# A change to a kernel

A Trainium2 kernel in Tile. Each change is traced through the code before it is run; then its result is given, and at the end why.

## The inputs

From the reference program:

~~~python
D_MODEL = 1024
BATCH = 1
SEQ = 256
DEPTH = 2
HEAD_DIM = 64
N_Q_HEADS = 8
N_KV_HEADS = 2
GQA_GROUP = N_Q_HEADS // N_KV_HEADS
ATTN_WIDTH = N_Q_HEADS * HEAD_DIM
KV_WIDTH = N_KV_HEADS * HEAD_DIM
QKV_COLS = ATTN_WIDTH + 2 * KV_WIDTH
CONV_WIDTH = D_MODEL - ATTN_WIDTH
IN_COLS = QKV_COLS + 3 * CONV_WIDTH
D_FF = 2752
BLOCK = 128
WINDOW = 128
N_BUCKETS = 32
MAX_DISTANCE = 128
GRID_W = 64
ROPE_THETA = 10000.0
SHORT_K = 3
HYENA_EMB = 33
HYENA_FILTER_WIDTH = 64
HYENA_MIN_DECAY = math.log(1e-2) / 0.3
HYENA_MAX_DECAY = math.log(1e-2) / 1.5
EPS = 1e-6
NEG_INF = -1e30
N_EVEN = (DEPTH + 1) // 2
N_ODD = DEPTH // 2
DA_HEADS = 4
DA_HEAD_DIM = 64
DA_WIDTH = DA_HEADS * 2 * DA_HEAD_DIM
CONV_CH = 512
CONV_WIDTH_2 = 31
SB_HEADS = 8
SB_HEAD_DIM = 64
SB_WIDTH = SB_HEADS * SB_HEAD_DIM
N_BRANCH = 3
Q_BLOCK = 128
MAX_POS_OFFSET = 1024
NEG_INF_2 = -1e30
IN_SIZES = (DA_WIDTH, DA_WIDTH, DA_WIDTH, 2 * CONV_CH, SB_WIDTH, SB_WIDTH, SB_WIDTH, N_BRANCH * D_MODEL)
def setup_inputs(seed=0):
    out = dict(first_inputs(seed))
    for name, value in second_inputs(seed + 1).items():
        if name != "x":
            out[name + "_2"] = value
    return out
def setup_inputs(seed=0):
    import zlib
    import numpy as np
    out = dict(_drawn_inputs(seed))
    spreads = {}
    factors = {'a_qk_g': 8.0,
     'a_sink': 8.0,
     'b_conv_b': 5.237,
     'c_qk_g': 8.0,
     'd_conv_b': 2.849,
     'd_f_b1': 3.05,
     'd_f_b2': 3.098,
     'd_f_b3': 3.26,
     'd_f_freq': 4.104,
     'norm_mix_g_2': 6.403,
     'qn_g_2': 8.0,
     'kn_g_2': 8.0,
     'lam_q1_2': 5.177,
     'lam_k1_2': 7.996,
     'lam_q2_2': 4.604,
     'lam_k2_2': 8.0,
     'subln_g_2': 6.625,
     'b_dw_2': 5.596,
     'conv_ln_g_2': 8.0,
     'conv_ln_b_2': 8.0,
     'b_proj_b_2': 6.734}
    for name, (base, spread) in spreads.items():
        noise = np.random.default_rng([zlib.crc32(name.encode()), seed]).standard_normal(out[name].shape)
        drawn = base * np.exp(spread * noise) if base else spread * noise
        out[name] = __import__('jax').numpy.asarray(drawn.astype(out[name].dtype))
    for name, factor in factors.items():
        out[name] = (out[name] * factor).astype(out[name].dtype)
    return out
~~~

## The kernel

This version passes the check below. Parts that the changes do not touch are left out, as marked.

~~~python
import itertools
import math
from contextlib import ExitStack, contextmanager
import numpy as np
import concourse.bass as bass
import concourse.tile as tile
from concourse import mybir
F32 = mybir.dt.float32
F32R = mybir.dt.float32r
BF = mybir.dt.bfloat16
I32 = mybir.dt.int32
AF = mybir.ActivationFunctionType
ALU = mybir.AluOpType
AX = mybir.AxisListType
PSUM = bass.MemoryType.PSUM
DRAM = bass.MemoryType.DRAM
P = 128
S = 256
D = 1024
EPS = 1e-6
NEG = -1e30
NRAW = 4
NHL = 3
OFF = 2000
OFFN = 5000
OFFT = 3000
QUIET = (2, 1)
FRESH = 3
XTRA = {"ffn0": ("b4", 0), "ffn": ("mraw", 0), "ab": ("G", 3), "cd": ("G", 2), "mix2": ("G", 2)}
PACE = {"ffn": 1.4, "mix": 0.5, "mix2": 1.0}
def constants():
# ... lines 32 to 57 left out
    L = S
# ... lines 59 to 70 left out
    ph = th.T / 1.0
# ... lines 72 to 74 left out
class Net:
    def __init__(self, tc, es, I, out):
        self.tc, self.nc, self.I, self.out = tc, tc.nc, I, out
        e = es.enter_context
        self.const = e(tc.tile_pool(name="const", bufs=1))
        self.wp = e(tc.tile_pool(name="wp", bufs=1))
        self.pp = e(tc.tile_pool(name="pp", bufs=1))
        self.ps = e(tc.tile_pool(name="ps", bufs=1, space=PSUM))
        self.dr = e(tc.tile_pool(name="dr", bufs=1, space=DRAM))
        self.fillers = []
        self.md, self.mods, self.mcol, self.mdone = {}, {}, {}, set()
        self.ph, self.bufs, self.late = None, {}, None
# ... lines 87 to 93 left out
        self.ident = self.const.tile([P, P], F32, name="ident")
        nc.sync.dma_start(self.ident, I["c_ident"])
        self.ones = self.const.tile([P, P], F32, name="ones")
        nc.vector.memset(self.ones, 1.0)
        self.x = [self.const.tile([P, D], F32, name=f"x{t}") for t in range(2)]
    @contextmanager
    def phase(self, **bufs):
        with self.tc.tile_pool(name="ph", bufs=1) as p:
            old = self.ph, self.bufs
            self.ph, self.bufs = p, bufs
            self.quiet, self.fresh = QUIET[1], FRESH
            yield
            self.flush()
            self.ph, self.bufs = old
    def open_side(self, **bufs):
        es = ExitStack()
        self.side = es.enter_context(self.tc.tile_pool(name="sd", bufs=1, side="right")), bufs
        return es
    def t(self, tag, shape, dt=F32, name=None):
        name = name or tag
        if tag in self.side[1]:
            return self.side[0].tile(shape, dt, name=name, tag=tag, bufs=self.side[1][tag])
        if isinstance(self.bufs[tag], str):
            tag = self.bufs[tag]
        return self.ph.tile(shape, dt, name=name, tag=tag, bufs=self.bufs[tag])
    def raw(self, shape):
        return self.wp.tile(shape, F32, name="raw", tag="raw", bufs=NRAW)
    def whl(self, tag, shape, dt=F32R):
        return self.wp.tile(shape, dt, name=tag, tag=tag, bufs=NHL)
    def row4(self, tag, shape, dt=F32):
        return self.pp.tile(shape, dt, name=tag, tag=tag, bufs={"hh": 4, "y": 2, "gt": 1, "macc": 1}[tag])
    def sm(self, shape, dt=F32, name="sm"):
        return self.pp.tile(shape, dt, name=name, tag="sm", bufs=28)
    def vt(self, shape, name):
        return self.pp.tile(shape, F32, name=name, tag="v", bufs=2)
    def after(self, ins):
        return self.tc.issue_after(ins.ins if hasattr(ins, "ins") else ins)
    def ns(self, shape, name):
        return self.pp.tile(shape, F32, name=name, tag="ns", bufs=8)
    def psum(self, tag):
        return self.ps.tile([P, 512], F32, name=tag, tag=tag, bufs={"mm": 4, "bg": 2, "tr": 1, "mod": 1}[tag])
    def psum4(self, tag):
        return self.psum(tag).rearrange("p (a b) -> p a b", a=4)
    def fill(self):
        while self.fillers:
            try:
                next(self.fillers[0])
                return
            except StopIteration:
                self.fillers.pop(0)
    def pump(self):
        if self.quiet > 0:
            self.quiet -= 1
            return
        if self.bg is not None:
            next(self.bg, None)
        self.credit += self.pace
        while self.credit >= 1.0:
            self.credit -= 1.0
            self.fill()
    def split_into(self, v, hi, lo, eng=None):
        self.nc.scalar.activation(hi, v, AF.Copy)
        (eng or self.nc.vector).tensor_tensor(lo, v, hi.bitcast(F32), op=ALU.subtract)
    def wsplit(self, raw, shape, rows=P, tag=None):
        if tag:
            hi, lo = (self.t(tag, shape, F32R, name=x) for x in ("whi", "wlo"))
        else:
            hi, lo = self.whl("whi", shape), self.whl("wlo", shape)
        with self.tc.high_priority(offset=OFF), ExitStack() as es:
            if self.wait is not None:
                es.enter_context(self.after(self.wait))
                self.wait = None
            self.split_into(raw, hi[:rows], lo[:rows], self.nc.gpsimd if self.fresh > 0 else None)
            self.fresh -= 1
        return hi, lo
    def mm3(self, acc, a, w, start, stop):
        mm = self.nc.tensor.matmul
        mm(acc, a[0], w[0], start=start, stop=False)
        mm(acc, a[0], w[1], start=False, stop=False)
        mm(acc, a[1], w[0], start=False, stop=stop)
    def rsqrt(self, v, tiles=None):
        nc = self.nc
        sh = list(v.shape)
        h, a, b = tiles or [self.sm(sh, name="rs") for _ in range(3)]
        hi = h.bitcast(I32)
        nc.vector.tensor_single_scalar(hi, v.bitcast(I32), 1, op=ALU.logical_shift_right)
        nc.vector.tensor_scalar(hi, hi, -1.0, float(0x5F3759DF), op0=ALU.mult, op1=ALU.add)
        for it in range(3):
            nc.vector.tensor_tensor(a, h, h, op=ALU.mult)
            nc.vector.scalar_tensor_tensor(b, a, -0.5, v, op0=ALU.mult, op1=ALU.mult)
            nc.vector.scalar_tensor_tensor(h, b, 1.5, h, op0=ALU.add, op1=ALU.mult)
        return h
    def transpose4(self, src, tag="tr", n=4):
        pt = self.psum4(tag)
        for j in range(n):
            self.nc.tensor.transpose(pt[:, j, :], src(j), self.ident)
        return pt
    def cond_cols(self, c, name):
        nc = self.nc
        r = self.sm([P, 8], name="cc")
        nc.sync.dma_start(r, c.rearrange("o (p k) -> (o p) k", k=8))
        t = self.const.tile([P, 8], F32, name=name)
        nc.scalar.activation(t, r, AF.Silu)
        return t
    def mod_unit(self, key, c):
# ... lines 199 to 201 left out
        cs = slice(c * D, c * D + D)
        wv = w.rearrange("(p k) n -> p k n", k=8)
        acc = self.row4("gt" if first and c == 0 else "macc", [P, D])
        def mac(raw, k):
            if k == 0:
                nc.vector.tensor_scalar(acc, raw, cond[:, 0:1], None, op0=ALU.mult)
            else:
                nc.vector.scalar_tensor_tensor(acc, raw, cond[:, k:k + 1], acc, op0=ALU.mult, op1=ALU.add)
# ... lines 210 to 221 left out
        t = self.mcol[key, c] = self.const.tile([P, 8], F32, name=f"mc_{key}_{c}")
        ps = self.psum("mod")
# ... lines 224 to 227 left out
        else:
# ... lines 229 to 232 left out
            if key not in self.md:
                self.md[key] = self.dr.tile([1, len(kinds) * D], F32, name="md_" + key)
# ... lines 235 to 242 left out
    def flush(self):
        f, self.late = self.late, None
        if f is not None:
            f()
    def mod(self, key):
        for c in range(len(self.mods[key][3])):
            yield from self.mod_unit(key, c)
    def ensure(self, key, c):
        while (key, c) not in self.mdone:
            assert self.fillers
            self.fill()
    def param(self, key, shape, src=None):
        t = self.pc[key] = self.const.tile(shape, F32, name="pc_" + "_".join(map(str, key)))
        if src is not None:
            self.nc.sync.dma_start(t, src)
        return t
    def norm_param(self, key, c, src):
        self.param(("g", key, c), [P, 8], src.rearrange("o (p k) -> (o p) k", k=8))
    def params(self):
        nc, I = self.nc, self.I
# ... lines 263 to 309 left out
    def scale_shift(self, key, c):
        self.ensure(key, c + 1)
        sh, sc = self.mcol[key, c], self.mcol[key, c + 1]
        gs, gg = self.pp.tile([P, 8], F32, name="gs", tag="gs", bufs=2), self.pc["g", key, c]
        self.nc.vector.scalar_tensor_tensor(gs, sc, 1.0, gg, op0=ALU.add, op1=ALU.mult)
        return gs, sh
    def gate_row(self, src):
        t = self.row4("gt", [P, D])
        self.nc.sync.dma_start(t, src.to_broadcast([P, D]))
        return t
    def ssq_half(self, t, c, again=False):
        nc = self.nc
        if c == 0 and not again:
            self.yq[t] = (self.row4("y", [P, D]), self.ns([P, 4], "ssq"))
        y, q = self.yq[t]
        cs = slice(c * 512, c * 512 + 512)
        self.sq = nc.scalar.activation(y[:, cs], self.x[t][:, cs], AF.Square, accum_out=q[:, c:c + 1])
        if c == 0:
            nc.vector.tensor_scalar(q[:, 2:3], q[:, 0:1], 1.0 / D, EPS, op0=ALU.mult, op1=ALU.add)
    def norm_rows(self, t):
        nc = self.nc
        y, q = self.yq[t]
        with self.tc.high_priority(offset=OFFN + OFFT * t):
            v = q[:, 3:4]
            nc.vector.scalar_tensor_tensor(v, q[:, 1:2], 1.0 / D, q[:, 2:3], op0=ALU.mult, op1=ALU.add)
            s = self.ns([P, 2], "rn")
            h, a = s[:, 0:1], s[:, 1:2]
            nc.vector.tensor_single_scalar(h.bitcast(I32), v.bitcast(I32), 1, op=ALU.logical_shift_right)
            nc.vector.tensor_scalar(h.bitcast(I32), h.bitcast(I32), -1.0, float(0x5F3759DF), op0=ALU.mult, op1=ALU.add)
            for c in (3.0, 12.0, 768.0):
                nc.vector.scalar_tensor_tensor(a, h, v, h, op0=ALU.mult, op1=ALU.mult)
                nc.vector.scalar_tensor_tensor(h, a, c, h, op0=ALU.subtract, op1=ALU.mult)
            nc.vector.tensor_scalar(y[:, :P], self.ident, h, -1.0 / 8192, op0=ALU.mult, op1=ALU.mult)
        self.yn[t] = y, h
    def normed(self, t):
        if t not in self.yn:
            self.norm_rows(t)
        return self.yn[t]
    def modulated(self, t):
# ... lines 349 to 351 left out
        y, _ = self.normed(t)
        (gs, sh), split = self.nrm
        v = self.vt([P, 8, P], "v")
        if split:
            a = self.row4("hh", [P, 8, P], F32R)
            b = self.row4("hh", [P, 8, P], F32R)
        with self.tc.high_priority(offset=OFFN):
            for g in range(2):
# ... lines 360 to 363 left out
                for j in range(4):
                    k = g * 4 + j
                    if j % 2:
                        nc.scalar.activation(v[:, k, :], pt[:, j, :], AF.Identity, scale=gs[:, k:k + 1], bias=sh[:, k:k + 1])
                    else:
                        nc.vector.tensor_scalar(v[:, k, :], pt[:, j, :], gs[:, k:k + 1], sh[:, k:k + 1],
                                                op0=ALU.mult, op1=ALU.add)
                if split:
# ... lines 372 to 374 left out
    def ahead_norm(self, t):
        if self.nrm is None:
            self.nrm = self.scale_shift(*self.next[0]), self.next[1]
        self.ht[t] = self.modulated(t)
    def begin(self, key, c, split=True):
        if self.nrm is None:
            self.nrm = self.scale_shift(key, c), split
        h = [self.modulated(t) for t in range(2)]
        self.mds, self.nrm = self.nrm[0], None
        if split:
            self.yn = {}
            return lambda k, t: (h[t][0][:, k, :], h[t][1][:, k, :])
        return h
    def load4(self, wv, q, c0, N):
        raw = self.raw([P, 4, N])
        self.nc.sync.dma_start(raw, wv[:, q * 4:q * 4 + 4, c0:c0 + N])
        return raw
    def gemm(self, H, wv, K, c0, N, acc, first=True, last=True):
        nc = self.nc
        for q in range(K // 4):
            raw = self.ahead.pop(0) if self.ahead else self.load4(wv, q, c0, N)
            for h in range(2):
                w = self.wsplit(raw[:, 2 * h:2 * h + 2, :], [P, 2, N])
                for t in range(2):
                    for j in range(2):
                        k = q * 4 + h * 2 + j
                        self.mm3(acc[t][:, :N], H(k, t), (w[0][:, j, :], w[1][:, j, :]),
                                 first and k == 0, last and k == K - 1)
            self.pump()
    def chunk(self, H, wv, c0, N=512, tag="mm"):
        acc = [self.psum(tag) for _ in range(2)]
        self.gemm(H, wv, 8, c0, N, acc)
        return acc
    def resid(self, t, c, acc, gate, mul):
        nc = self.nc
        cs = slice(c * 512, c * 512 + 512)
        tmp = self.t("rt2", [P, 512])
        with self.tc.high_priority(offset=OFFN + OFFT * t):
            nc.vector.scalar_tensor_tensor(tmp, acc, mul, gate[:, cs], op0=ALU.mult, op1=ALU.mult)
            nc.vector.tensor_tensor(self.x[t][:, cs], self.x[t][:, cs], tmp, op=ALU.add)
            self.ssq_half(t, c)
    def last_gemm(self, units, gate, extra, mul=1.0):
        nc = self.nc
        n = len(units)
# ... lines 419 to 431 left out
        for t in range(2):
            for c in range(2):
                for i, w, a in tail:
                    self.mm3(acc[t][c], a(t), w(c), i == 0, i == n - 1)
                self.resid(t, c, acc[t][c], gate, mul)
            if t == 0:
                self.wait = self.sq
# ... lines 439 to 443 left out
        def mk(i):
            def f():
                q, j = divmod(i, 2)
                if j == 0:
                    raw = hold[q] = self.raw([P, 2, D])
                    w(raw, q)
                pn = sizes[i]
                hi, lo = self.wsplit(hold[q][:pn, j, :], [P, D], pn, tag if i >= len(sizes) - extra else None)
                if j == 1:
                    self.pump()
                return lambda c: (hi[:pn, c * 512:c * 512 + 512], lo[:pn, c * 512:c * 512 + 512])
            return f
# ... lines 456 to 476 left out
    def ffn(self, w1, w3, w2, norm, gate_fn, first):
        nc = self.nc
        bufs = dict(b4=3, s1=7, s2=4) if first else dict(mraw=6)
        with self.phase(G=24, sl=4, rt2=2, **bufs):
            H = self.begin(*norm)
# ... lines 482 to 486 left out
            G = {}
            for n in range(6):
                if n < 5:
                    a1 = self.chunk(H, w1v, n * 512)
                    a3 = self.chunk(H, w3v, n * 512)
                    A = [(a1[t], a3[t]) for t in range(2)]
                    N = 512
                else:
# ... lines 495 to 506 left out
                    A = [(acc[t][:, :192], acc[t][:, 192:384]) for t in range(2)]
                    N = 192
# ... lines 509 to 511 left out
            if first:
                for _ in self.bg:
                    pass
                self.bg = None
            gate = gate_fn()
            def load(raw, q):
                if q < 10:
                    nc.sync.dma_start(raw, w2[q * 256:q * 256 + 256].rearrange("(k p) n -> p k n", p=P))
                else:
                    nc.sync.dma_start(raw[:, 0, :], w2[2560:2688])
                    nc.sync.dma_start(raw[:64, 1, :], w2[2688:2752])
            sizes = [P] * 21 + [64]
            XT = XTRA["ffn0" if first else "ffn"]
            def HG(k, t):
                pn = sizes[k]
                h, lo = G[k // 4, t]
                return h[:pn, k % 4, :], lo[:pn, k % 4, :]
            self.last_gemm(self.k_units(load, HG, sizes, *XT), gate, XT[1], 0.5)
    def attn_prep(self, H, wv):
        nc = self.nc
        aq = self.chunk(H, wv, 0)
        akv = self.chunk(H, wv, 512, 256)
        T = []
        ss = self.sm([P, 20], name="ss")
        for t in range(2):
# ... lines 537 to 539 left out
            nc.vector.tensor_copy(q[:, 512:768], akv[t][:, :256])
            sq = self.vt([P, 640], "sq")
            nc.scalar.activation(sq, q[:, :640], AF.Square)
            nc.vector.tensor_reduce(ss[:, t * 10:t * 10 + 10], sq.rearrange("p (h d) -> p h d", d=64),
# ... lines 544 to 552 left out
    def qkT(self, Q, K, gcol):
        nc = self.nc
        qT = self.vt([P, 4, S], "qT")
        kz = [self.t("kz", [P, S], name="kz") for _ in range(2)]
        nc.gpsimd.memset(kz[0], 0.0)
# ... lines 558 to 574 left out
    def attn(self, qT, kz, T, bias=None, sink=None):
# ... lines 576 to 578 left out
        for half in range(2):
            PT = {}
# ... lines 581 to 624 left out
    def padded(self, src, pl, pr):
        nc = self.nc
        o = self.t("pad", [P, 4, pl + S + pr])
        nc.gpsimd.memset(o[:, :, 0:pl], 0.0)
        if pr:
            nc.gpsimd.memset(o[:, :, pl + S:pl + S + pr], 0.0)
        for t in range(2):
            pt = self.transpose4(lambda c: src[t][:, c::4])
            nc.scalar.activation(o[:, :, pl + t * P:pl + t * P + P], pt, AF.Copy)
        return o
    def short_conv(self, u, cw, cb, q):
        nc = self.nc
        o = self.t("B4", [P, 4, S], name="sc")
        for c in range(4):
            i = q * 4 + c
            nc.vector.tensor_scalar(o[:, c, :], u[:, c, 1:257], cw[:, 1, i:i + 1], cb[:, i:i + 1],
                                    op0=ALU.mult, op1=ALU.add)
            for j, a in ((0, 0), (2, 2)):
                nc.vector.scalar_tensor_tensor(o[:, c, :], u[:, c, a:a + S], cw[:, j, i:i + 1], o[:, c, :],
                                               op0=ALU.mult, op1=ALU.add)
        return o
    def chunk_sb(self, H, wv, c0):
        acc = self.chunk(H, wv, c0)
        o = []
        for t in range(2):
            s = self.t("e2", [P, 512], name="csb")
            self.nc.scalar.activation(s, acc[t], AF.Copy)
            o.append(s)
        return o
    def out_proj(self, w, parts, gate, xt):
        nc = self.nc
        wa = [w[0:512].rearrange("(k p) n -> p k n", p=P), w[512:1024].rearrange("(p k) n -> p k n", k=4)]
        def load(raw, q):
            i = 1 - q // 2
            nc.sync.dma_start(raw, wa[i][:, (q % 2) * 2:(q % 2) * 2 + 2, :])
        def H(k, t):
            h, lo = parts[1 - k // 4]
            return h[:, k % 4, t * P:t * P + P], lo[:, k % 4, t * P:t * P + P]
        self.last_gemm(self.k_units(load, H, [P] * 8, *xt), gate, xt[1])
    def t5_bias(self, table):
        nc, I = self.nc, self.I
# ... lines 666 to 671 left out
        scr = self.t5scr = self.dr.tile([P, 8, 512], F32, name="t5scr")
# ... lines 673 to 680 left out
    def load_bias(self):
        nc, scr = self.nc, self.t5scr
        bias = []
        for t in range(2):
            b = [self.t("G", [P, 4, S], name="bias") for _ in range(2)]
            for h in range(2):
                for g in range(2):
                    src = bass.AP(tensor=scr.tensor, offset=scr.offset + g * 2048 + h * 1024 + 255 - 128 * t,
                                  ap=[[4095, P], [512, 2], [1, S]])
                    nc.sync.dma_start(b[h][:, g * 2:g * 2 + 2, :], src)
            bias.append(b)
        return bias
    def mixer_ab(self, w_in, w_out, norm, gate_fn):
        nc, I = self.nc, self.I
        with self.phase(G=6, b4=6, mraw=2, kz=2, e2=4, pad=1, B4=3, rt2=2):
            gcol, sink, cw, cb = (self.pc[k] for k in (("gcol",), ("sink",), ("cw", "ab"), ("cb", "ab")))
            H = self.begin(*norm)
            wv = w_in.rearrange("(p k) n -> p k n", k=8)
            T = self.attn_prep(H, wv)
# ... lines 700 to 716 left out
    def sin_reduce(self, r, n, arg):
        nc = self.nc
        nc.vector.tensor_scalar(n, arg, float(np.float32(1 / (2 * math.pi))), 12582912.0, op0=ALU.mult, op1=ALU.add)
        nc.vector.tensor_scalar(n, n, 12582912.0, None, op0=ALU.subtract)
        c1 = 6.28125
        c2 = float(np.float32(2 * math.pi - c1))
        c3 = 2 * math.pi - c1 - c2
        nc.vector.scalar_tensor_tensor(r, n, -c1, arg, op0=ALU.mult, op1=ALU.add)
        nc.vector.scalar_tensor_tensor(r, n, -c2, r, op0=ALU.mult, op1=ALU.add)
        nc.vector.scalar_tensor_tensor(r, n, -c3, r, op0=ALU.mult, op1=ALU.add)
        nc.vector.tensor_scalar(r, r, 3.1415925, -3.1415925, op0=ALU.min, op1=ALU.max)
    def hyena(self):
        nc, I = self.nc, self.I
# ... lines 730 to 733 left out
        nc.sync.dma_start(z, I["c_hz"])
        ws = []
        for i, n in enumerate(("d_f_w1", "d_f_w2", "d_f_w3")):
            k = 33 if i == 0 else 64
            w = self.t("s1", [64, 64], name="fw")
            nc.sync.dma_start(w[:k], I[n][0])
            ws.append((w, k))
        hp = self.t("s1", [P, S], name="hp")
        nc.gpsimd.memset(hp, 0.0)
        cur = z
        for i in range(3):
            w, k = ws[i]
            ps = self.psum("bg")
            nc.tensor.matmul(ps[:64, :S], w[:k, :], cur[:k, :], start=True, stop=True)
# ... lines 748 to 778 left out
        ps = self.psum("bg")
# ... lines 780 to 784 left out
        self.hrn = self.const.tile([P, 4], F32, name="hrn")
        nc.vector.tensor_copy(self.hrn, self.rsqrt(v))
        yield
        sd = []
# ... lines 789 to 796 left out
        self.Kd = self.dr.tile([P, 2, 2, 512], F32, name="Kd")
# ... lines 798 to 807 left out
    def mixer_cd(self, w_in, w_out, norm, gate_fn):
        nc, I = self.nc, self.I
        with self.phase(G=4, b4=5, kz=2, e2=6, pad=2, B4=6, rt2="e2", w1=3, tab=1):
# ... lines 811 to 820 left out
            H = self.begin(*norm)
            wv = w_in.rearrange("(p k) n -> p k n", k=8)
            T = self.attn_prep(H, wv)
            R = []
            for t in range(2):
                r = self.t("b4", [P, 640], name="rope")
                for i, (h0, nh) in enumerate(((0, 8), (8, 2))):
                    xv = T[t][:, h0 * 64:(h0 + nh) * 64].rearrange("p (h d e) -> p h d e", d=32, e=2)
                    rv = r[:, h0 * 64:(h0 + nh) * 64].rearrange("p (h e d) -> p h e d", d=32, e=2)
                    for e, op in ((0, ALU.subtract), (1, ALU.add)):
                        tmp = self.t("w1", [P, 8, 32], name="rtmp")
                        tb = [tab[:, t, i, 2 * e + n, None, :].to_broadcast([P, nh, 32]) for n in range(2)]
                        nc.vector.tensor_tensor(rv[:, :, e, :], xv[:, :, :, 0], tb[0], op=ALU.mult)
                        nc.vector.tensor_tensor(tmp[:, :nh, :], xv[:, :, :, 1], tb[1], op=ALU.mult)
                        nc.vector.tensor_tensor(rv[:, :, e, :], rv[:, :, e, :], tmp[:, :nh, :], op=op)
                R.append(r)
            qT, kz = self.qkT([R[t][:, :512] for t in range(2)], [R[t][:, 512:640] for t in range(2)], None)
# ... lines 838 to 853 left out
            Y = [self.t("B4", [P, 2, 512], name="Y") for _ in range(2)]
            for f in range(2):
                Z = []
# ... lines 857 to 861 left out
                K = []
# ... lines 863 to 887 left out
    def setup2(self):
        nc, I = self.nc, self.I
        trig = self.t("s1", [P, 2, P], name="trig")
        nc.sync.dma_start(trig, I["c_trig"][:, 0:2, :])
        self.bmask = self.const.tile([P, 3, P], BF, name="bmask")
        nc.vector.tensor_copy(self.bmask[:, 0:2, :], trig)
        nc.vector.tensor_copy(self.bmask[:, 2, :], self.ident)
        self.tri = self.const.tile([P, P], F32, name="tri")
        nc.sync.dma_start(self.tri, I["c_trig"][:, 2, :])
        self.mean512 = self.const.tile([P, P], F32, name="mean512")
# ... lines 898 to 910 left out
        self.cs = self.const.tile([P, 2, 2, 32], F32, name="cs")
# ... lines 912 to 915 left out
        self.iota = self.const.tile([P, 64], F32, name="iota")
        nc.sync.dma_start(self.iota, I["c_iota"].to_broadcast([P, 64]))
        self.jcol = self.const.tile([64, 1], F32, name="jcol")
        nc.sync.dma_start(self.jcol, I["c_iota"].rearrange("o j -> j o"))
        yield
    def diff_prep(self, H, wv, l):
        nc, I = self.nc, self.I
# ... lines 923 to 928 left out
        T = [self.t("G", [P, 2, 512], name="qk2") for _ in range(2)]
# ... lines 930 to 940 left out
        for t in range(2):
            sq = self.vt([P, 2, 512], "sq2")
            nc.scalar.activation(sq, T[t], AF.Square)
            nc.vector.tensor_reduce(ss[:, t * 16:t * 16 + 16], sq.rearrange("p a (h d) -> p (a h) d", d=64),
# ... lines 945 to 947 left out
        r = self.rsqrt(v)
        qT = self.vt([P, 4, S], "qT2")
        kz = [self.t("b4", [P, 4, S], name="kz2") for _ in range(2)]
        nc.gpsimd.memset(kz[0][64:], 0.0)
        nc.gpsimd.memset(kz[1][:64], 0.0)
        for t in range(2):
            x = T[t].rearrange("p a (h d) -> p (a h) d", d=64)
            nc.vector.tensor_tensor(x, x, r[:, t * 16:t * 16 + 16, None].to_broadcast([P, 16, 64]), op=ALU.mult)
            R = self.t("b4", [P, 2, 512], name="rope2")
            xv = T[t].rearrange("p a (h e d) -> p a h e d", d=32, e=2)
            rv = R.rearrange("p a (h e d) -> p a h e d", d=32, e=2)
            for e, op in ((0, ALU.subtract), (1, ALU.add)):
                tmp = self.t("b2", [P, 2, 8, 32], name="rt")
                tb = [tab[:, t, 2 * e + n, :, None, :].to_broadcast([P, 2, 8, 32]) for n in range(2)]
                nc.vector.tensor_tensor(rv[:, :, :, e, :], xv[:, :, :, e, :], tb[0], op=ALU.mult)
                nc.vector.tensor_tensor(tmp, xv[:, :, :, 1 - e, :], tb[1], op=ALU.mult)
                nc.vector.tensor_tensor(rv[:, :, :, e, :], rv[:, :, :, e, :], tmp, op=op)
            ts = slice(t * P, t * P + P)
            pt = self.transpose4(lambda j: R[:, 0, j * P:j * P + P], "bg")
# ... lines 967 to 972 left out
        nc, I = self.nc, self.I
# ... lines 974 to 1034 left out
        nc, I = self.nc, self.I
# ... lines 1036 to 1073 left out
        ps = self.psum("tr")
# ... lines 1075 to 1079 left out
        ps = self.psum("tr")
# ... lines 1081 to 1159 left out
    def mixer2(self, l, norm, gate_fn):
        nc, I = self.nc, self.I
        with self.phase(G=5, mraw=2, b4=6, b2=5, rt2="b2"):
            es = self.open_side(B4=2, pad=1, b3=1, e2=4, cw=1, tap=1)
            H = self.begin(*norm)
            self.wr = self.pp.tile([P, 8, 64], F32, name="wr", tag="wr", bufs=1)
# ... lines 1166 to 1176 left out
            def gates(i):
                g = [self.t("G", [P, D], name="gate2") for _ in range(2)]
                for c in range(2):
                    acc = self.chunk(H, wv, 4096 + i * D + c * 512)
                    for t in range(2):
                        nc.scalar.activation(g[t][:, c * 512:c * 512 + 512], acc[t], AF.Sigmoid)
                return g
            M = [self.row4("y", [P, D]) for _ in range(2)]
            mh = [self.row4("hh", [P, 8, P], F32R) for _ in range(4)]
            bb = self.row4("gt", [P, D])
            nc.sync.dma_start(bb, I["b_proj_b_2"][l:l + 1].to_broadcast([P, D]))
            pr = {0: (ya, I["w_proj_a_2"][l].rearrange("(k p) n -> p k n", p=P)),
                  1: (yb, I["w_proj_b_2"][l].rearrange("(p k) n -> p k n", k=4)),
                  2: (yc, I["w_proj_c_2"][l].rearrange("(k p) n -> p k n", p=P))}
            for n, i in enumerate((0, 2, 1)):
                G = gates(i)
                (h, lo), w = pr[i]
                for c in range(2):
# ... lines 1195 to 1197 left out
                    for t in range(2):
# ... lines 1199 to 1202 left out
                        if i == 1:
                            tmp = self.t("rt2", [P, 512])
                            nc.vector.tensor_tensor(tmp, bb[:, cs], g, op=ALU.mult)
                            nc.vector.tensor_tensor(M[t][:, cs], M[t][:, cs], tmp, op=ALU.add)
                        nc.vector.tensor_tensor(g, acc[t], g, op=ALU.mult)
                        nc.vector.tensor_tensor(M[t][:, cs], M[t][:, cs], g, op=ALU.add)
                        if i == 1:
                            pt = self.transpose4(lambda j: M[t][:, (c * 4 + j) * P:(c * 4 + j) * P + P], "bg")
                            ks = slice(c * 4, c * 4 + 4)
                            self.split_into(pt, mh[2 * t][:, ks, :], mh[2 * t + 1][:, ks, :])
            gate = gate_fn()
            w = I["w_out_2"][l].rearrange("(k p) n -> p k n", p=P)
            def load(raw, q):
                nc.sync.dma_start(raw, w[:, 2 * q:2 * q + 2, :])
            xt = XTRA["mix2"]
            self.last_gemm(self.k_units(load, lambda k, t: (mh[2 * t][:, k, :], mh[2 * t + 1][:, k, :]), [P] * 8, *xt), gate, xt[1])
    def route(self, hT, l):
        nc, I = self.nc, self.I
        wr, br = self.wr, self.pc["br", l]
        ps = self.psum("bg")
        for t in range(2):
            for k in range(8):
                nc.tensor.matmul(ps[:, t * 64:t * 64 + 64], hT[t][:, k, :], wr[:, k, :], start=(t == 0 and k == 0),
                                 stop=(t == 1 and k == 7), skip_group_check=True)
        def r2(name):
            return self.t("r2", [P, 2, 64], name=name)
        def r8(name):
            return self.sm([P, 2, 8], name=name)
        sc, bi, g8, mr, sel, wt = (r2(n) for n in ("sc", "bi", "g8", "mr", "sel", "w"))
        nc.scalar.activation(sc, ps[:, :P].rearrange("p (t e) -> p t e", t=2), AF.Sigmoid)
        nc.vector.tensor_tensor(bi, sc, br[:, None, :].to_broadcast([P, 2, 64]), op=ALU.add)
        for t in range(2):
            for i in range(0, 64, 8):
                nc.vector.max(g8[:, t, i:i + 8], bi[:, t, i:i + 8])
        gsc, m8, gm, pen, t8 = (r8(n) for n in ("gsc", "m8", "gm", "pen", "t8"))
        nc.vector.tensor_tensor(gsc, g8[:, :, 0::8], g8[:, :, 1::8], op=ALU.add)
        for t in range(2):
            nc.vector.max(m8[:, t, :], gsc[:, t, :])
        nc.vector.memset(m8[:, :, 4:8], 3e38)
        for t in range(2):
            nc.vector.match_replace(gm[:, t, :], m8[:, t, :], gsc[:, t, :], -3e38)
        nc.vector.tensor_scalar(gm, gm, -2e38, None, op0=ALU.is_lt)
        nc.vector.tensor_scalar(pen, gm, -1.0, 1e30, op0=ALU.add, op1=ALU.mult)
        bv = bi.rearrange("p t (g e) -> p (t g) e", e=8)
        nc.vector.tensor_tensor(bv, bv, gm.rearrange("p t g -> p (t g)")[:, :, None].to_broadcast([P, 16, 8]), op=ALU.mult)
        nc.vector.tensor_tensor(bv, bv, pen.rearrange("p t g -> p (t g)")[:, :, None].to_broadcast([P, 16, 8]), op=ALU.add)
        for t in range(2):
            nc.vector.max(t8[:, t, :], bi[:, t, :])
        for t in range(2):
            nc.vector.match_replace(mr[:, t, :], t8[:, t, :], bi[:, t, :], -3e38)
        nc.vector.tensor_scalar(sel, mr, -2e38, None, op0=ALU.is_lt)
        nc.vector.tensor_tensor(wt, sel, sc, op=ALU.mult)
        sw = self.sm([P, 2, 2], name="sw")
        nc.vector.tensor_reduce(sw[:, 0, :], wt, axis=AX.X, op=ALU.add)
        nc.vector.tensor_scalar(sw[:, 0, :], sw[:, 0, :], 1e-20, None, op0=ALU.add)
        nc.vector.reciprocal(sw[:, 1, :], sw[:, 0, :])
        for t in range(2):
            nc.vector.tensor_scalar(wt[:, t, :], wt[:, t, :], sw[:, 1, t:t + 1], 2.5, op0=ALU.mult, op1=ALU.mult)
        tri = self.tri
        pp = self.psum("bg")
        nc.tensor.matmul(pp[:, :P], tri, sel.rearrange("p t e -> p (t e)"), start=True, stop=False, skip_group_check=True)
        nc.tensor.matmul(pp[:, 64:128], self.ones, sel[:, 0, :], start=False, stop=False, skip_group_check=True)
        for t in range(2):
            nc.tensor.matmul(pp[:, 128:192], self.ones, sel[:, t, :], start=False, stop=False, skip_group_check=True)
            nc.tensor.matmul(pp[:64, 192:193], sel[:, t, :], self.ones[:, 0:1], start=False, stop=(t == 1),
                             skip_group_check=True)
        pos1, posm = r2("pos1"), r2("posm")
        nc.vector.scalar_tensor_tensor(pos1, pp[:, :P].rearrange("p (t e) -> p t e", t=2), 1.0, sel,
                                       op0=ALU.add, op1=ALU.mult)
        nc.vector.tensor_scalar(posm, pos1, -1.0, None, op0=ALU.add)
        cnt = self.t("r", [P, 65], name="cnt")
        nc.vector.tensor_copy(cnt[:, :64], pp[:, 128:192])
        nc.vector.tensor_copy(cnt[:64, 64:65], pp[:64, 192:193])
        return tuple([a[:, t, :] for t in range(2)] for a in (pos1, posm, wt)) + (cnt,)
    def overflow_list(self, pos1, w, cnt):
        nc = self.nc
        ovb = self.t("r", [32, 64], name="ovb")
        tmp = self.t("r", [32, 64], name="ovt")
        ovc = self.sm([64, 2], name="ovc")
        for dst, t_, src in ((ovb, tmp, cnt[:32, :64]), (ovc[:, 0:1], ovc[:, 1:2], cnt[:64, 64:65])):
            nc.vector.tensor_scalar(dst, src, 64.5, None, op0=ALU.is_gt)
            for v in (128.5, 192.5):
                nc.vector.tensor_scalar(t_, src, v, None, op0=ALU.is_gt)
                nc.vector.tensor_tensor(dst, dst, t_, op=ALU.add)
        ps = self.psum("bg")
# ... lines 1288 to 1291 left out
        oq = self.t("w1", [32, 2, 64], name="oq")
        nc.vector.tensor_tensor(tmp, d, ovb, op=ALU.is_lt)
        nc.vector.scalar_tensor_tensor(oq[:, 0, :], d, 0.0, tmp, op0=ALU.is_ge, op1=ALU.mult)
        nc.vector.tensor_scalar(d, d, 1.0, -64.0, op0=ALU.add, op1=ALU.mult)
        nc.vector.tensor_tensor(oq[:, 1, :], d, oq[:, 0, :], op=ALU.mult)
# ... lines 1297 to 1302 left out
        for t in range(2):
            nc.tensor.transpose(pt[:64, t, :], pos1[t], self.ident)
            nc.tensor.transpose(pt[:64, 2 + t, :], w[t], self.ident)
        pw = self.t("yy", [64, 4, P], name="pw")
        nc.vector.tensor_copy(pw, pt[:64])
        ps = self.psum("bg")
# ... lines 1309 to 1329 left out
    def swiglu_rows(self, ps):
        nc = self.nc
        sl = self.t("w1", [P, S], name="sl2")
        g = self.t("w1", [P, S], name="g2")
        nc.scalar.activation(sl, ps[:, :S], AF.Silu)
        nc.vector.tensor_tensor(g, ps[:, S:], sl, op=ALU.mult)
        return g
    def pair_in(self, xd, c0, W):
        nc = self.nc
        ps = self.psum("bg")
        for m in range(2):
            for k in range(8):
                for e in range(2):
                    nc.tensor.matmul(ps[e * 64:e * 64 + 64, m * S:m * S + S], xd(k, c0 + e * 64), W[e][m](k),
                                     start=(m == 0 and k == 0), stop=(k == 7), skip_group_check=True)
        return ps
    def pair_out(self, ps, W, Dw, cw, gate):
        nc = self.nc
        g = self.swiglu_rows(ps)
        pt = self.psum4("tr")
        for k in range(2):
            nc.tensor.transpose(pt[:, k, :], g[:, k::2], self.ident)
        for t in range(2):
            nc.tensor.transpose(pt[:, 2 + t, :], Dw[t][:, cw:cw + P], self.ident)
        gT = self.t("w1", [P, 2, P], name="gT")
        nc.scalar.activation(gT, pt[:, 0:2, :], AF.Copy)
        Sm = self.t("w1", [P, 2, P], F32R, name="Sm")
        ws = self.sm([P, 1], name="ws")
        nc.vector.tensor_scalar(Sm, pt[:, 2:4, :], 0.0, None, op0=ALU.is_gt)
        nc.vector.tensor_reduce(ws, pt[:, 2:4, :], axis=AX.XY, op=ALU.add)
        yh = self.t("yy", [P, D], F32R, name="yh")
        yl = self.t("yy", [P, D], F32R, name="yl")
        for c in range(2):
            cs = slice(c * 512, c * 512 + 512)
            py = self.psum("mm")
            for k in range(2):
                for e in range(2):
                    nc.tensor.matmul(py[e * 64:e * 64 + 64, :], gT[:, k, e * 64:e * 64 + 64], W[e][2](k)[:, cs],
                                     start=(k == 0), stop=(k == 1))
            nc.vector.scalar_tensor_tensor(py, py, ws, gate[:, cs], op0=ALU.mult, op1=ALU.mult)
            self.split_into(py, yh[:, cs], yl[:, cs])
        return Sm, yh, yl
    def combine(self, pairs, norm=None):
        nc = self.nc
        n = len(pairs)
        for t in range(2):
            for c in range(2):
                cs = slice(c * 512, c * 512 + 512)
                ps = self.psum("mm")
                for i, (Sm, yh, yl) in enumerate(pairs):
                    nc.tensor.matmul(ps, Sm[:, t, :], yh[:, cs], start=(i == 0), stop=False)
                    nc.tensor.matmul(ps, Sm[:, t, :], yl[:, cs], start=False, stop=(i == n - 1))
                with self.tc.high_priority(offset=OFFN if norm else 0):
                    nc.vector.tensor_tensor(self.x[t][:, cs], self.x[t][:, cs], ps, op=ALU.add)
                    if norm:
                        self.ssq_half(t, c, norm == "again")
            if norm:
                self.norm_rows(t)
    def add_gated(self, t, cs, ps, gate):
        nc = self.nc
        tmp = self.row4("y", [P, 512])
        nc.vector.tensor_tensor(tmp, ps, gate[:, cs], op=ALU.mult)
        nc.vector.tensor_tensor(self.x[t][:, cs], self.x[t][:, cs], tmp, op=ALU.add)
    def load_w8(self, src, slot):
        nc = self.nc
        if slot in ("hl", "yy"):
            a = [self.whl(x, [P, 4 * S], F32) if slot == "hl" else self.t("yy", [P, 4 * S], name="ws") for x in ("whi", "wlo")]
            for i in range(2):
                nc.sync.dma_start(a[i], src[:, i, :])
            return a
        w = self.raw([P, 2, 4 * S]) if slot == "raw" else self.t("ring", [P, 2, 4 * S])
        nc.sync.dma_start(w, src)
        return [w[:, 0, :], w[:, 1, :]]
    def load_pair(self, l, experts, slots):
        out = [[], []]
        for n in ("w1_2", "w3_2", "w2_2"):
            w = self.I[n][l]
            for o, e in zip(out, experts):
                s = w[e:e + 1] if isinstance(e, int) else w[bass.ds(e, 1)]
                if n == "w2_2":
                    a = self.load_w8(s.rearrange("o (p k) n -> p (o k) n", k=2), next(slots))
                    o.append(lambda k, a=a: a[k])
                else:
                    a = self.load_w8(s.rearrange("o (p h k) n -> p (o h) (k n)", h=2, k=4), next(slots))
                    o.append(lambda k, a=a: a[k // 4][:, (k % 4) * S:(k % 4) * S + S])
        return out
    def shared_in(self, l, hT, SL):
        nc, I = self.nc, self.I
        sw, gT = [], self.pp.tile([P, 2, 2, P], F32, name="gTs", tag="wr", bufs=1)
        for n in ("ws1_2", "ws3_2"):
            sw.append(self.load_w8(I[n][l].rearrange("(p h k) n -> p h (k n)", h=2, k=4), next(SL)))
        acc = [self.psum("mm") for _ in range(2)]
        for t in range(2):
            for m in range(2):
                for k in range(8):
                    nc.tensor.matmul(acc[t][:, m * S:m * S + S], hT[t][:, k, :],
                                     sw[m][k // 4][:, (k % 4) * S:(k % 4) * S + S],
                                     start=(m == 0 and k == 0), stop=(k == 7), skip_group_check=True)
        for t in range(2):
            g = self.swiglu_rows(acc[t])
            pt = self.psum4("tr")
            for k in range(2):
                nc.tensor.transpose(pt[:, k, :], g[:, k::2], self.ident)
            nc.scalar.activation(gT[:, t], pt[:, 0:2, :], AF.Copy)
        return gT
    def shared_out(self, l, gT, gate, SL):
        w = self.load_w8(self.I["ws2_2"][l].rearrange("(p k) n -> p k n", k=2), next(SL))
        for t in range(2):
            for c in range(2):
                cs = slice(c * 512, c * 512 + 512)
                py = self.psum("mm")
                for k in range(2):
                    self.nc.tensor.matmul(py, gT[:, t, k, :], w[k][:, cs], start=(k == 0), stop=(k == 1))
                self.add_gated(t, cs, py, gate)
    def overflow_dispatch(self, xo, Dw, pov, wov, hh, hl, gs, sh):
        nc = self.nc
        Dh = self.t("w1", [P, 2, 2, 64], F32R, name="Dho")
# ... lines 1447 to 1451 left out
        for kk in range(2):
            ps = self.psum4("mm")
            for j in range(4):
                k = kk * 4 + j
                for t in range(2):
                    dv = Dh[:, t].rearrange("p e s -> p (e s)")
                    for i, h in enumerate((hh, hl)):
                        nc.tensor.matmul(ps[:, j, :], h[t][:, k, :], dv, start=(j == 0 and t == 0 and i == 0),
                                         stop=(t == 1 and i == 1), skip_group_check=True)
            for j in range(4):
                k = kk * 4 + j
                nc.scalar.activation(xo[:, k, :], ps[:, j, :], AF.Identity, scale=gs[:, k:k + 1], bias=sh[:, k:k + 1])
    def dispatch(self, h, posm, w, hh, hl, gs, sh):
        nc = self.nc
        Dh, Dw = [], []
        es = slice(h * 4, h * 4 + 4)
        for t in range(2):
            d = self.t("D2", [P, 4, 64], F32R, name="Dh")
            nc.vector.tensor_tensor(d, self.iota[:, None, :].to_broadcast([P, 4, 64]),
                                    posm[t][:, es, None].to_broadcast([P, 4, 64]), op=ALU.is_equal)
            dw = self.t("D2", [P, S], name="Dw")
            nc.vector.tensor_tensor(dw.rearrange("p (e s) -> p e s", e=4), d.bitcast(F32),
                                    w[t][:, es, None].to_broadcast([P, 4, 64]), op=ALU.mult)
            Dh.append(d)
            Dw.append(dw)
        xd = self.t("xd", [P, 8, S])
        for kk in range(4):
            ps = self.psum("mm")
            for j in range(2):
                k = kk * 2 + j
                for t in range(2):
                    for n, a in enumerate((hh, hl)):
                        nc.tensor.matmul(ps[:, j * S:j * S + S], a[t][:, k, :], Dh[t], start=(j + t + n == 0),
                                         stop=(t + n == 2), skip_group_check=True)
            for j in range(2):
                k = kk * 2 + j
                if j == 0:
                    nc.scalar.activation(xd[:, k, :], ps[:, :S], AF.Identity, scale=gs[:, k:k + 1], bias=sh[:, k:k + 1])
                else:
                    nc.vector.tensor_scalar(xd[:, k, :], ps[:, S:], gs[:, k:k + 1], sh[:, k:k + 1],
                                            op0=ALU.mult, op1=ALU.add)
        return xd, Dw
    def moe(self, l, gate_fn):
        nc, I = self.nc, self.I
        with self.ring, self.phase(r=7, r2=8, D2=8, w1=8, yy=6, xd=2):
            hT = self.begin(f"b{l}", 3, False)
            gs, sh = self.mds
            hh, hl = [], []
            for t in range(2):
                y, r = self.yn.pop(t)
                a = self.row4("hh", [P, 8, P], F32R)
                b = self.row4("hh", [P, 8, P], F32R)
                nc.gpsimd.tensor_scalar(y, self.x[t], r, -1.0 / 8192, op0=ALU.mult, op1=ALU.mult)
                v = y.rearrange("t (p k) -> t k p", k=8)
                nc.scalar.activation(a, v, AF.Copy)
                nc.gpsimd.tensor_tensor(b, v, a.bitcast(F32), op=ALU.subtract)
                hh.append(a)
                hl.append(b)
            with self.tc.high_priority(offset=OFFN):
                pos1, posm, w, cnt = self.route(hT, l)
            slots = ["ring"] * 3 + ["raw"] * NRAW + ["hl"] * NHL
            SL = itertools.chain(slots, ["yy"] * 2, itertools.cycle(slots))
            gate = gate_fn()
            gT = self.shared_in(l, hT, SL)
            nxt = self.dispatch(0, posm, w, hh, hl, gs, sh)
            nw = self.load_pair(l, [0, 1], SL)
            pairs = []
            for h in range(16):
                xd, Dw = nxt
                for pr in range(2):
                    W, e = nw, h * 4 + pr * 2 + 2
                    if e < 64:
                        nw = self.load_pair(l, [e, e + 1], SL)
                    ps = self.pair_in(lambda k, c: xd[:, k, c:c + 64], pr * P, W)
                    if pr == 0 and h:
                        self.combine(pairs)
                        pairs = []
                    if pr == 0 and h == 2:
                        self.shared_out(l, gT, gate, SL)
                    if pr == 0:
                        pass
                    elif h < 15:
                        nxt = self.dispatch(h + 1, posm, w, hh, hl, gs, sh)
                    else:
                        xo = self.t("xd", [P, 8, P], name="xo")
                        Do = self.t("D2", [P, 2, 2, 64], name="Do")
                        self.overflow_dispatch(xo, Do, pov, wov, hh, hl, gs, sh)
                    pairs.append(self.pair_out(ps, W, Dw, pr * P, gate))
                if h == 3:
                    pov, wov, el = self.overflow_list(pos1, w, cnt)
            self.combine(pairs, l == 0 and "first")
            if l == 0:
                wv = I["w_in_2"][1].rearrange("(p k) n -> p k n", k=8)
                self.ahead = [self.load4(wv, q, c * 512, 512) for c in range(2) for q in range(2)]
            slots = itertools.chain(["ring"] * 3, ["hl"] * 3)
            n = nc.values_load(el[0:1, 32:33], min_val=0, max_val=31)
            with self.tc.For_i(0, n, 2):
                W = self.load_pair(l, [nc.sync.value_load(el[0:1, i:i + 1], min_val=0, max_val=63) for i in range(2)], slots)
                def advance():
                    for a in (pov, wov):
                        s = self.t("w1", [P, 2, 36], name="shf")
                        nc.vector.tensor_copy(s, a)
                        nc.vector.tensor_copy(a[:, :, :34], s[:, :, 2:])
                    s = self.t("w1", [1, 40], I32, name="els")
                    nc.vector.tensor_copy(s, el)
                    nc.vector.tensor_copy(el[:, :30], s[:, 2:32])
                    self.overflow_dispatch(xo, Do, pov, wov, hh, hl, gs, sh)
                dw = [Do[:, t].rearrange("p e s -> p (e s)") for t in range(2)]
                pair = self.pair_out(self.pair_in(lambda k, c: xo[:, k, c:c + 64], 0, W), W, dw, 0, gate)
                self.combine([pair], l == 0 and "again")
                advance()
    def load_x(self, src):
        for t in range(2):
            self.nc.sync.dma_start(self.x[t], src[t * P:t * P + P])
            for c in range(2):
                self.ssq_half(t, c)
    def store_x(self, dst):
        for t in range(2):
            self.nc.sync.dma_start(dst[t * P:t * P + P], self.x[t])
    def bias8(self, key, b, n):
        return self.param(("bm", key), [P, n, 8], b.rearrange("o (c p k) -> (o p) c k", p=P, k=8))
    def start_mods(self):
        I = self.I
        self.cond = [self.cond_cols(I["c"], "cond1")]
        self.mods["a0"] = (self.cond[0], I["w_mod"][0], self.bias8("a0", I["b_mod"][0:1], 9), "ccr" * 3)
        self.norm_param("a0", 0, I["norm_g"][0, 0:1])
        self.fillers.append(self.mod("a0"))
    def more_mods(self):
        I = self.I
        cond = self.cond_cols(I["c_2"], "cond2")
        self.mods["a1"] = (self.cond[0], I["w_mod"][1], self.bias8("a1", I["b_mod"][1:2], 9), "ccr" * 3)
        for l in range(2):
            self.mods[f"b{l}"] = (cond, I["w_mod_2"][l], self.bias8(f"b{l}", I["b_mod_2"][l:l + 1], 6),
                                  ["c", "c", "r"] * 2)
        self.fillers += [self.mod(k) for k in ("a1", "b0", "b1")]
    def gate(self, key, c):
        self.ensure(key, c)
        return self.gate_row(self.md[key][:, c * D:c * D + D])
    def sub1(self, l, i):
        I = self.I
        key = f"a{l}"
        norm = key, 3 * i
        self.next = [((f"a{l}", 3 * i + 3), True), ((f"a{l + 1}", 0), True), (("b0", 0), True)][0 if i < 2 else 1 + l]
        def gate():
            return self.gate(key, 3 * i + 2)
        if i == 1:
            self.pace = PACE["mix"]
            (self.mixer_ab, self.mixer_cd)[l](I["w_in"][l], I["w_out"][l], norm, gate)
        else:
            self.pace = PACE["ffn"]
            j = i // 2
            self.ffn(I["ffn_w1"][l, j], I["ffn_w3"][l, j], I["ffn_w2"][l, j], norm, gate, l == 0 and i == 0)
    def sub2m(self, l):
        self.pace = PACE["mix2"]
        key = f"b{l}"
        self.next = (key, 3), False
        self.mixer2(l, (key, 0), lambda: self.gate(key, 2))
    def sub2f(self, l):
        key = f"b{l}"
        self.ensure(key, 5)
        self.moe(l, lambda: self.gate(key, 5))
    def setup(self):
        yield from self.params()
        yield from self.t5_bias(self.I["rel_table"])
        yield from self.hyena()
        yield from self.setup2()
    def run(self):
        I = self.I
        self.load_x(I["x"][0])
        self.start_mods()
        for l in range(2):
            for i in range(3):
                self.sub1(l, i)
        for l in range(2):
            self.sub2m(l)
            self.sub2f(l)
        self.store_x(self.out[0])
NAMES = """x c rel_table norm_g w_mod b_mod w_in w_out ffn_w1 ffn_w3 ffn_w2 a_qk_g a_sink b_conv_w b_conv_b c_qk_g
# ... lines 1630 to 1633 left out
def kernel(**inputs):
# ... lines 1635 to 1642 left out
    for name, a in arrays.items():
        aps[name[3:]] = nc.dram_tensor(name, a.shape, mybir.dt.from_np(a.dtype), kind="ExternalInput").ap()
    out = nc.dram_tensor("out_0", (1, S, D), F32, kind="ExternalOutput").ap()
# ... lines 1646 to 1651 left out
~~~

## The check

Each version is built for the chip and then run in the instruction-level simulator with its race detector on. The run must end, and the outputs must be finite and agree with the reference within bounds. A version can fail by a data race, a semaphore race, a deadlock, NaN or inf, wrong values, a read of memory that it has not written, or a refusal by the build. The simulator fills memory that was never written with NaN and refuses most reads of bytes that still belong to an earlier tile. Tile gives a tile its slot at its first write; tiles of one tag take their slots in the order in which the code first writes them, while other ready work may be reordered; a deadlock over slots is found when the kernel is built.

## Change 1, to the kernel above

~~~diff
--- before.py
+++ after.py
@@ -1392,8 +1392,10 @@
         nc.vector.tensor_tensor(self.x[t][:, cs], self.x[t][:, cs], tmp, op=ALU.add)
     def load_w8(self, src, slot):
         nc = self.nc
-        if slot in ("hl", "yy"):
-            a = [self.whl(x, [P, 4 * S], F32) if slot == "hl" else self.t("yy", [P, 4 * S], name="ws") for x in ("whi", "wlo")]
+        if slot in ("hl", "yy", "y", "v"):
+            sh = [P, 4 * S]
+            a = [self.whl(x, sh, F32) if slot == "hl" else self.t("yy", sh, name="ws") if slot == "yy" else
+                 self.row4("y", sh) if slot == "y" else self.vt(sh, "vs") for x in ("whi", "wlo")]
             for i in range(2):
                 nc.sync.dma_start(a[i], src[:, i, :])
             return a
@@ -1510,7 +1512,7 @@
             with self.tc.high_priority(offset=OFFN):
                 pos1, posm, w, cnt = self.route(hT, l)
             slots = ["ring"] * 3 + ["raw"] * NRAW + ["hl"] * NHL
-            SL = itertools.chain(slots, ["yy"] * 2, itertools.cycle(slots))
+            SL = itertools.chain(slots, ["yy"] * 2, itertools.cycle(["y", "v"] + slots))
             gate = gate_fn()
             gT = self.shared_in(l, hT, SL)
             nxt = self.dispatch(0, posm, w, hh, hl, gs, sh)
~~~

### Trace

1. The diff, in order.
 - Hunk 1, `load_w8`: slot names "y" and "v" are added. Each takes two [P, 1024] F32 tiles (4 KiB per partition each), "y" from `row4("y", sh)` and "v" from `vt(sh, "vs")`, filled by two DMAs of `src[:, i, :]`. Tags "y" and "v" each have `bufs=2`.
 - Hunk 2, `moe`: the cycled part of `SL` becomes y, v, ring×3, raw×4, hl×3. No PSUM tag or explicit semaphore is edited.

2. Shapes and space. `row4("y", [P, D])` and `vt([P, 8, P], "v")` are already 4 KiB per partition, so neither tag grows. `[P, 4 * S]` is 1024 columns, as for "hl", and the readers `a[k]` and `a[k // 4][:, ...]` see the same shapes. Both halves are written by DMA before any matmul reads them. The operands are F32 SBUF tiles, as before. Nothing fails here.

3. Slot sequence by hand. `shared_in` takes ring, ring. P0 (experts 0, 1) takes ring, raw×4, hl. P1 takes hl, hl, yy, yy, y, v. P2 takes ring×3, raw×3. P3 takes raw, hl×3, y, v. P4 takes ring×3, raw×3. P5 takes raw, hl×3, y, v. The order inside `load_pair` is w1, w3, w2, so the y and v entries of P1, P3 and P5 are the `w2_2` weights, read only in `pair_out`. One "y" entry occupies both "y" slots.

4. Does P1 collide with the earlier owners? The "v" tiles hold `hT`, last read in `route` and `shared_in`, both before P1's load in code. The "y" tiles came from `self.yn.pop(t)` and feed `a` and `b` through `v = y.rearrange(...)`, also earlier. Their releases depend on nothing of P1, so P1's DMAs merely wait for them.

5. Other users of "y" during the expert loop: `add_gated` has `tmp = self.row4("y", [P, 512])`, called four times by `shared_out` at `pr == 0 and h == 2`. Which weights hold "y" then? At h=2, pr=0, `e = 2*4 + 0 + 2 = 10`, so `nw = self.load_pair(l, [e, e + 1], SL)` loads P5 before `shared_out` is reached. P5's w2 for expert 10 takes both "y" slots, after P3's pair was released by its `pair_out` at h=1, pr=1.

6. When does P5 give "y" back? P5 becomes `W` at h=2, pr=1, and its w2 is read by `W[e][2](k)[:, cs]` in that trip's `pair_out`. Tiles of one tag are first written in code order, so the `tmp` tiles cannot pass P5's load. The first `tmp` therefore waits for `pair_out(P5)`.

7. Could `pair_out(P5)` run while `add_gated` waits? Tag "mm" has 4 buffers. At h=2, pr=0, `combine(pairs)` uses four "mm" tiles, each drained by its add into `x`, independent of "y". `shared_out` then writes four `py = self.psum("mm")`, t=0..1 by c=0..1. Each is read by `nc.vector.tensor_tensor(tmp, ps, gate[:, cs], op=ALU.mult)`, which has no slot for `tmp`. All four "mm" slots remain held.

8. The next "mm" users in code are `pair_out(P4)` (two `py`) at the end of that trip, then `dispatch(3)` and `pair_out(P5)` at pr=1. `pair_out(P4)` needs a `py` that `shared_out` has not released. `pair_out(P5)` comes behind it in the same tag. The ring closes: `tmp` needs "y" from P5's w2; that release needs `pair_out(P5)`; that needs "mm"; "mm" needs the `shared_out` multiplies; those need `tmp`.

9. Can reordering escape? Moving `add_gated` ahead of P5's DMA, or `pair_out(P5)` ahead of `shared_out`, would each break the first-write order of its tag. The old sequence put no weights in "y", so `tmp` had two free slots and each `py` drained.

10. Remaining places. `shared_out` takes one ring, after which odd pairs take hl×3, y, v, ring. The final `combine` with `ssq_half` asks for "y" after P31's `pair_out`, so that order is sound. The `For_i` loop uses its own `slots` of ring and hl, and `norm == "again"` reuses `self.yq`. `swiglu_rows` and `dispatch` use neither tag.

11. Weighing: the shapes, data and space hold. The cycle at h=2 uses only printed code, does not depend on timing, and occurs already for l=0. A deadlock over slots is found when the kernel is built, so it precedes any simulated value. The forecast is a deadlock over "y" and "mm".

Verdict before the run: it deadlocks (chance of passing: 4 in 100).

### Result

The version deadlocked.

~~~text
DeadlockException: Deadlock detected!
Tile gt_17165 (needed by I-17166, InstDMACopy from kernel.py::1187) is waiting for a slot of tag 'gt' (without tag= or offset=, a tile's tag is its name) of pool 'pp' (bufs=1); all of that tag's slots are held by gt_11415.
Tile Dh_12724 (needed by I-12725, InstTensorTensor from kernel.py::1472) is waiting for a slot of tag 'D2' of pool 'ph' (bufs=8); all of that tag's slots are held by Dh_12186, Dh_12190, Dh_12429, Dh_12433, Dw_12188, Dw_12192, Dw_12431, Dw_12435.
Tile y_12087 (needed by I-12088, InstTensorTensor from kernel.py::1391) is waiting for a slot of tag 'y' (without tag= or offset=, a tile's tag is its name) of pool 'pp' (bufs=2); all of that tag's slots are held by y_12017, y_12018.
Tile mm_12125 (needed by I-12126, InstMatmult from kernel.py::1367) is waiting for a slot of tag 'mm' (without tag= or offset=, a tile's tag is its name) of pool 'ps' (bufs=4); all of that tag's slots are held by mm_12084, mm_12090, mm_12096, mm_12102.
Tile raw_12149 (needed by I-12150, InstDMACopy from kernel.py::1403) is waiting for a slot of tag 'raw' (without tag= or offset=, a tile's tag is its name) of pool 'wp' (bufs=4); all of that tag's slots are held by raw_11880, raw_11882, raw_12145, raw_12147.
Tile vs_12288 (needed by I-12290, InstDMACopy from kernel.py::1400) is waiting for a slot of tag 'v' of pool 'pp' (bufs=2); all of that tag's slots are held by vs_12021, vs_12022.
Tile ring_12384 (needed by I-12385, InstDMACopy from kernel.py::1403) is waiting for a slot of tag 'ring' (without tag= or offset=, a tile's tag is its name) of pool 'sd' (bufs=3); all of that tag's slots are held by ring_12141, ring_12143, ring_12292.
Tile whi_12567 (needed by I-12569, InstDMACopy from kernel.py::1400) is waiting for a slot of tag 'whi' (without tag= or offset=, a tile's tag is its name) of pool 'wp' (bufs=3); all of that tag's slots are held by whi_12272, whi_12276, whi_12280.
[cut]
~~~

## Trying a fix

Steps 5 to 8 found it: `y_12087`, the `tmp` of `add_gated`, waits behind P5's weights `y_12017` and `y_12018`, while `mm_12125` of `pair_out` waits behind four undrained `py` tiles, 12084 to 12102. Multiplying within `ps` needs no "y" slot and keeps the new weight slots.

~~~diff
--- before.py
+++ after.py
@@ -1388,7 +1388,6 @@
     def add_gated(self, t, cs, ps, gate):
         nc = self.nc
-        tmp = self.row4("y", [P, 512])
-        nc.vector.tensor_tensor(tmp, ps, gate[:, cs], op=ALU.mult)
-        nc.vector.tensor_tensor(self.x[t][:, cs], self.x[t][:, cs], tmp, op=ALU.add)
+        nc.vector.tensor_tensor(ps, ps, gate[:, cs], op=ALU.mult)
+        nc.vector.tensor_tensor(self.x[t][:, cs], self.x[t][:, cs], ps, op=ALU.add)
     def load_w8(self, src, slot):
         nc = self.nc
~~~

Each `py` now drains with no new tile, so `pair_out(P4)` and `pair_out(P5)` get their "mm" slots and P5's weights are released. Each operation still has one PSUM input, and `pair_out` already multiplies in place. No space is added. Later odd pairs take "y" and "v" only after earlier pairs, and the final `ssq_half` follows P31's `pair_out`. The residual risk is a hidden order fault around left-out lines, which weighs little. Chance of passing: 92 in 100.

The patched version passed the check.

The run confirms that draining `py` in place ends the slot cycle and keeps the values within bounds; the patched version was not run on a chip. It cures the fault, adds no wait on a weight load and keeps the whole change. It gives up an earlier release: each `py` now holds its "mm" slot until the add into `x`. A `tmp` under tag "yy", already 4 KiB wide, is another place, untested.

## Why change 1 failed

The check states the rule: a tile gets its slot at its first write, and tiles of one tag are first written in code order, so where a prefetch holds all of a tag's slots, a later user of that tag waits for its release even where the prefetch is read later still. Before the change `SL` put no weights in "y", so the `tmp` of `add_gated` had two slots that no pending `pair_out` held.

On a chip. The build stops while the instructions are being ordered, so no program exists and nothing reaches a chip.

The trace in hindsight. Steps 5 to 8 decided it and hold, and the message names the tiles in those roles. The message bears out step 9: first-write order gave no escape.

Recounted: P1, P3 and P5 end in y, v, and `shared_out` takes one ring. P7 then takes hl×3, y, v, ring, so from there "y" holds the `w3_2` of the pair's second expert and is released by `pair_in`. The pass fits step 10, which found the final `ssq_half` sound.

Step 4's owner of "v" rests partly on left-out lines of `modulated`; the verdict did not need it. No second fault showed in the patched version.

To carry over. When a tag gains long-lived prefetched tiles, list every other user of that tag between the prefetch and its release. Check whether all the slots can be held there, and whether the release itself needs such a user to run first, be it for its data or, as here, to free a second tag, "mm".
